# Reordering the first two blocks of the MLP up-projection, with the last token-set transposes moved to other PSUM banks and one activation part given its own buffer

A Trainium2 kernel in raw Bass, reviewed for correctness before it was run.

## The reference

~~~python
import jax, jax.numpy as jnp
from jax import lax
import numpy as np
D_MODEL = 1024
BATCH = 1
SEQ = 1024
DEPTH = 1
GRID_W = 64
MIX_WIDTH = D_MODEL
NA_HEADS = 8
NA_HEAD_DIM = 64
NA_WIDTH = NA_HEADS * NA_HEAD_DIM
NA_WIN_R = 8
NA_WIN_C = 16
NA_QCB = 16
NA_KCB = 32
NA_NCB = GRID_W // NA_QCB
HG_HEADS = 4
HG_DK = 128
HG_DV = 128
HG_FDIM = HG_HEADS * HG_DK
HG_WIDTH = HG_HEADS * HG_DV
HG_CHUNK = 64
D_FF = 4 * D_MODEL
RMS_EPS = 1e-6
SPLIT_SIZES = (NA_WIDTH, NA_WIDTH, NA_WIDTH, HG_FDIM, HG_FDIM, HG_FDIM, HG_WIDTH, HG_WIDTH)
D_IN_PROJ = 3 * NA_WIDTH + 3 * HG_FDIM + 2 * HG_WIDTH
kernel_name = "hybrid_natten_hgrn2_encoder_block"
def _rmsnorm(x, w):
    xf = x.astype(jnp.float32)
    y = xf * lax.rsqrt(jnp.mean(xf * xf, axis=-1, keepdims=True) + RMS_EPS)
    return (y * w.astype(jnp.float32)).astype(x.dtype)
def _neighbourhood_attention(qa, ka, va, qn_w, kn_w, rpb, rows):
    B, S, _ = qa.shape
    wr = min(NA_WIN_R, rows)
    def to_grid(t, w):
        t = _rmsnorm(t.reshape(B, S, NA_HEADS, NA_HEAD_DIM).astype(jnp.float32), w) if w is not None \
            else t.reshape(B, S, NA_HEADS, NA_HEAD_DIM).astype(jnp.float32)
        return t.reshape(B, rows, GRID_W, NA_HEADS, NA_HEAD_DIM).transpose(0, 3, 1, 2, 4)
    q = to_grid(qa, qn_w)
    k = to_grid(ka, kn_w)
    v = to_grid(va, None)
    qcol = np.arange(GRID_W).reshape(NA_NCB, NA_QCB)
    band_start = np.clip(np.arange(NA_NCB) * NA_QCB - NA_WIN_C // 2, 0, GRID_W - NA_KCB)
    band_cols = band_start[:, None] + np.arange(NA_KCB)[None, :]
    col_start = np.clip(qcol - NA_WIN_C // 2, 0, GRID_W - NA_WIN_C)
    kc = band_cols[:, None, :]
    col_mask = (kc >= col_start[..., None]) & (kc < col_start[..., None] + NA_WIN_C)
    col_idx = np.clip(kc - qcol[..., None] + NA_WIN_C - 1, 0, 2 * NA_WIN_C - 2)
    k_band = k[:, :, :, band_cols]
    v_band = v[:, :, :, band_cols]
    q_blk = jnp.moveaxis(q.reshape(B, NA_HEADS, rows, NA_NCB, NA_QCB, NA_HEAD_DIM), 2, 0)
    rpb_cols = rpb.astype(jnp.float32)[:, :, col_idx]
    mask = jnp.asarray(col_mask)[:, :, None, :]
    scale = NA_HEAD_DIM ** -0.5
    def row_block(inp):
        r, q_r = inp
        start = jnp.clip(r - wr // 2, 0, rows - wr)
        k_r = lax.dynamic_slice_in_dim(k_band, start, wr, axis=2)
        v_r = lax.dynamic_slice_in_dim(v_band, start, wr, axis=2)
        s = jnp.einsum('bhnqd,bhrnkd->bhnqrk', q_r, k_r) * scale
        ridx = start + jnp.arange(wr, dtype=jnp.int32) - r + NA_WIN_R - 1
        bias = jnp.transpose(rpb_cols[:, ridx], (0, 2, 3, 1, 4))
        s = jnp.where(mask, s + bias, -jnp.inf)
        p = jax.nn.softmax(s, axis=(-2, -1))
        return jnp.einsum('bhnqrk,bhrnkd->bhnqd', p, v_r)
    o = lax.map(row_block, (jnp.arange(rows, dtype=jnp.int32), q_blk))
    o = jnp.moveaxis(o, 0, 2).reshape(B, NA_HEADS, S, NA_HEAD_DIM)
    return o.transpose(0, 2, 1, 3).reshape(B, S, NA_WIDTH)
def _gla_chunk_scan(q, k, log_f, v):
    B, H, S, dk = q.shape
    dv = v.shape[-1]
    n = S // HG_CHUNK
    def chunks(t):
        return jnp.moveaxis(t.reshape(B, H, n, HG_CHUNK, t.shape[-1]), 2, 0)
    qc, kc, vc = chunks(q), chunks(k), chunks(v)
    bc = jnp.cumsum(chunks(log_f), axis=3)
    incl = jnp.tril(jnp.ones((HG_CHUNK, HG_CHUNK), dtype=bool))
    def step(state, inp):
        qi, ki, bi, vi = inp
        o_inter = jnp.einsum('bhid,bhdv->bhiv', qi * jnp.exp(bi), state)
        diff = bi[:, :, :, None, :] - bi[:, :, None, :, :]
        decay = jnp.exp(jnp.where(incl[:, :, None], diff, -jnp.inf))
        a = jnp.einsum('bhid,bhjd,bhijd->bhij', qi, ki, decay)
        o = o_inter + jnp.einsum('bhij,bhjv->bhiv', a, vi)
        b_last = bi[:, :, -1:, :]
        state = jnp.exp(b_last[:, :, 0, :])[..., None] * state + \
            jnp.einsum('bhjd,bhjv->bhdv', ki * jnp.exp(b_last - bi), vi)
        return state, o
    s0 = jnp.zeros((B, H, dk, dv), jnp.float32)
    _, o = lax.scan(step, s0, (qc, kc, bc, vc))
    return jnp.moveaxis(o, 0, 2).reshape(B, H, S, dv)
def _hgrn2_bidirectional(hq, hf_fwd, hf_bwd, hi, hg, lb_f, lb_b, gnorm_w):
    B, S, _ = hq.shape
    def heads(t, d):
        return t.reshape(B, S, HG_HEADS, d).transpose(0, 2, 1, 3)
    q = heads(hq.astype(jnp.float32), HG_DK)
    v = heads(hi.astype(jnp.float32), HG_DV)
    def gate(hf, lb):
        f = lb + (1.0 - lb) * jax.nn.sigmoid(hf.astype(jnp.float32))
        return heads(1.0 - f, HG_DK), heads(jnp.log(f), HG_DK)
    k_f, lf_f = gate(hf_fwd, lb_f)
    k_b, lf_b = gate(hf_bwd, lb_b)
    o_fwd = _gla_chunk_scan(q, k_f, lf_f, v)
    flip = lambda t: jnp.flip(t, axis=2)
    o_bwd = flip(_gla_chunk_scan(flip(q), flip(k_b), flip(lf_b), flip(v)))
    o = (o_fwd + o_bwd).transpose(0, 2, 1, 3)
    g = hg.astype(jnp.float32).reshape(B, S, HG_HEADS, HG_DV)
    o = _rmsnorm(o, gnorm_w) * jax.nn.silu(g)
    return o.reshape(B, S, HG_WIDTH)
def setup_inputs(seed: int = 0) -> dict:
    key = jax.random.key(seed)
    ks = jax.random.split(key, 14)
    f32 = jnp.float32
    nrm = lambda k, shape, s: jax.random.normal(k, shape, f32) * s
    return {
        "x": jax.random.normal(ks[0], (BATCH, SEQ, D_MODEL), f32),
        "w_in": nrm(ks[1], (DEPTH, D_MODEL, D_IN_PROJ), D_MODEL ** -0.5),
        "w_out": nrm(ks[2], (DEPTH, MIX_WIDTH, D_MODEL), MIX_WIDTH ** -0.5),
        "attn_norm_w": 1.0 + nrm(ks[3], (DEPTH, D_MODEL), 0.02),
        "mlp_norm_w": 1.0 + nrm(ks[4], (DEPTH, D_MODEL), 0.02),
        "q_norm_w": 1.0 + nrm(ks[5], (DEPTH, NA_HEAD_DIM), 0.02),
        "k_norm_w": 1.0 + nrm(ks[6], (DEPTH, NA_HEAD_DIM), 0.02),
        "rpb": nrm(ks[7], (DEPTH, NA_HEADS, 2 * NA_WIN_R - 1, 2 * NA_WIN_C - 1), 0.02),
        "hg_norm_w": 1.0 + nrm(ks[8], (DEPTH, HG_DV), 0.02),
        "lb_fwd": 1.0 + nrm(ks[9], (DEPTH + 1, HG_FDIM), 0.1),
        "lb_bwd": 1.0 + nrm(ks[10], (DEPTH + 1, HG_FDIM), 0.1),
        "w_up": nrm(ks[11], (DEPTH, D_MODEL, D_FF), D_MODEL ** -0.5),
        "w_down": nrm(ks[12], (DEPTH, D_FF, D_MODEL), D_FF ** -0.5),
    }
def reference(x, w_in, w_out, attn_norm_w, mlp_norm_w, q_norm_w, k_norm_w, rpb,
              hg_norm_w, lb_fwd, lb_bwd, w_up, w_down):
    B, S, D = x.shape
    rows = S // GRID_W
    split_idx = [int(i) for i in np.cumsum(SPLIT_SIZES)[:-1]]
    lbf_all = jnp.cumsum(jax.nn.softmax(lb_fwd.astype(jnp.float32), axis=0), axis=0)
    lbb_all = jnp.cumsum(jax.nn.softmax(lb_bwd.astype(jnp.float32), axis=0), axis=0)
    h = x
    for layer in range(DEPTH):
        u = _rmsnorm(h, attn_norm_w[layer])
        proj = jnp.einsum('bsd,de->bse', u, w_in[layer])
        qa, ka, va, hq, hff, hfb, hi, hg = jnp.split(proj, split_idx, axis=-1)
        y_na = _neighbourhood_attention(qa, ka, va, q_norm_w[layer], k_norm_w[layer], rpb[layer], rows)
        y_hg = _hgrn2_bidirectional(hq, hff, hfb, hi, hg, lbf_all[layer], lbb_all[layer], hg_norm_w[layer])
        mix = jnp.concatenate([y_na, y_hg], axis=-1).astype(h.dtype)
        h = h + jnp.einsum('bse,ed->bsd', mix, w_out[layer])
        u = _rmsnorm(h, mlp_norm_w[layer])
        a = jnp.square(jax.nn.relu(jnp.einsum('bsd,df->bsf', u, w_up[layer])))
        h = h + jnp.einsum('bsf,fd->bsd', a, w_down[layer])
    return h
_drawn_inputs = setup_inputs
def setup_inputs(seed=0):
    import zlib
    import numpy as np
    out = dict(_drawn_inputs(seed))
    spreads = {}
    factors = {'attn_norm_w': 3.204,
     'mlp_norm_w': 10.432,
     'q_norm_w': 8.0,
     'k_norm_w': 8.0,
     'rpb': 64.0,
     'hg_norm_w': 6.439}
    for name, (base, spread) in spreads.items():
        noise = np.random.default_rng([zlib.crc32(name.encode()), seed]).standard_normal(out[name].shape)
        drawn = base * np.exp(spread * noise) if base else spread * noise
        out[name] = __import__('jax').numpy.asarray(drawn.astype(out[name].dtype))
    for name, factor in factors.items():
        out[name] = (out[name] * factor).astype(out[name].dtype)
    return out
~~~

## The kernel before

This version passed the check below.

Parts that the change does not touch are left out, as marked.

~~~python
from contextlib import ExitStack
import numpy as np
import concourse.bass as bass
from concourse import mybir
F32 = mybir.dt.float32
F32R = mybir.dt.float32r
U8 = mybir.dt.uint8
I32 = mybir.dt.int32
ALU = mybir.AluOpType
ACT = mybir.ActivationFunctionType
P = 128
D = 1024
S = 1024
KT = D // P
TT = S // P
HALF = 512
NA_HEADS, NA_DIM = 8, 64
PAIRS = NA_HEADS // 2
GRID = 64
NG, NB = 4, 4
BAND = 32
BAND_START = [0, 8, 24, 32]
BAND_CLASS = [0, 1, 1, 2]
CLASS_SHIFT = [0, -8, -16]
KEY_ROW0 = [0, 0, 4, 8]
KEY_ROWS = [8, 12, 12, 8]
MASK_ROW0 = [4, 0, 0, 0]
TILE_W = [r * BAND for r in KEY_ROWS]
TILE_OFF = [0, 256, 640, 1024]
STEP_W = 1280
KG_GROUPS = [(0, 1), (0, 1, 2), (1, 2, 3), (2, 3)]
KG0 = [0, 0, 1, 2]
STEPS = PAIRS * NB
BIAS_ROWS = 28
BIAS_OFF = [0, 8 * BAND, 8 * BAND, 20 * BAND]
RPB_PITCH = 64
HG_HEADS = 4
CHUNK = 128
NCH = S // CHUNK
HALVES = [1, 2, 4, 8, 16, 32, 64]
NHALF = len(HALVES)
NLEV = NHALF + 1
EPS = 1e-6
BIG = 1e30
GATE_MIN = -41.0
RING, STAGE = 4, 2
FBLK = 2
OUT_BLOCKS = KT // FBLK
UPS = 4 * D // (2 * P)
UP_ORDER = (1, 7, 5, 6, 2, 4, 3)
UP_SEQ = [(0, 1), (0, 2), (1, 1), (1, 2), (0, 7), (1, 7), (0, 5), (1, 5), (0, 6), (0, 4), (0, 3), (1, 6), (1, 4), (1, 3)]
UP_SEQ += [(j, p) for j in range(2, UPS) for p in UP_ORDER]
UP_AT = {jp: n for n, jp in enumerate(UP_SEQ)}
SUMMED = (7, 5, 6, 3)
SUMS = {jp: sum(p in SUMMED for _, p in UP_SEQ[:n + 1]) for n, jp in enumerate(UP_SEQ)}
SETS = (1, 2, 7, 5, 3, 6, 4)
SET_BANK = (4, 5, 6, 7, 4, 5, 6, 7, 1, 5, 3, 7, 1, 5, 0, 1, 5, 0, 1, 5, 0, 1, 5, 0, 5, 0, 5, 0)
TURNED_AT = {(1, 1, 2): 8, (1, 1, 3): 9, (1, 2, 0): 10, (1, 2, 1): 11, (1, 2, 2): 12, (1, 2, 3): 13, (0, 7, 0): 14,
             (0, 7, 1): 15, (0, 7, 2): 16, (0, 7, 3): 17, (1, 7, 0): 18, (1, 7, 1): 19, (0, 5, 2): 20, (0, 5, 3): 21,
             (1, 5, 0): 22, (1, 5, 1): 23, (0, 6, 0): 24, (0, 6, 1): 25, (0, 6, 2): 26, (0, 6, 3): 27}
UP_BANK = {1: 0, 2: 0, 6: 1, 7: 2, 4: 2, 5: 3, 3: 3}
DOWNS = 4
DOWN_ORDER = (1, 5, 6, 3, 7, 2, 4)
DOWN_SUMMED = (5, 6, 7, 4)
SLOTS = 14 * DOWNS
W_SLOTS = 4
C_Q, C_K, C_V, C_HQ, C_FF, C_FB, C_HV, C_HG = [512 * i for i in range(8)]
M_HG, M_NA = 0, NHALF * P
M_END = M_NA + 3 * BIAS_ROWS * BAND
def shape_tables():
    f = np.zeros((P, 3 * P), np.float32)
    f[:, 0:P] = np.eye(P)
    for h in range(2):
        f[64 * h:64 * h + 64, P + 64 * h:P + 64 * h + 64] = 1.0 / 64
    f[:, 2 * P:] = 1.0 / P
    m = np.zeros((P, M_END), np.uint8)
    j, i = np.arange(P)[:, None], np.arange(P)[None, :]
    for n, s in enumerate(HALVES):
        m[:, n * P:(n + 1) * P] = (j // (2 * s) == i // (2 * s)) & (j // s != i // s)
    p = np.arange(P)
# ... lines 81 to 102 left out
UT_AFTER = {1: (8, 9, 10, 11), 2: (12, 13, 14, 15)}
UT_SPREAD = {(0, 3): (8, 9, 10, 11), (1, 1): (12, 13, 14, 15)}
UT_TAKEN = [(8, 9, 10, 11), (12, 13, 14, 15), (), ()]
TILES = weight_tiles()
N_IN = 32
N_TILES = len(TILES)
# ... lines 109 to 117 left out
UNITS = proj_units()
UNIT = {u: n for n, u in enumerate(UNITS)}
TILE_OF = {("in", c): n for n, (k, c) in enumerate(TILES) if k == "in"}
COL = {"q": C_Q, "k": C_K, "ff": C_FF, "fb": C_FB, "hq": C_HQ, "hg": C_HG}
BEFORE = 16 + 6
STEP_UNIT = {s: BEFORE + 1 + s for s in range(-2, 9)}
VALUE_UNITS = {10: (0, 1, 2), 11: (3, 4, 5), 12: (6, 7, 8), 13: (9, 10, 11), 14: (12, 13), 15: (14, 15)}
BANDS_BEFORE = {14: (2, 3, 4), 15: (5, 6), 16: (7, 8), 17: (9, 10, 11), 18: (12, 13, 14), 19: (15,)}
FIRST_HEAD = list(range(UNIT[("ff", 0, 0)], UNIT[("hq", 0, 1)] + 1))
PIECES = 10
# ... lines 128 to 130 left out
UNIT_STEPS = [[[_steps.pop(0) for _ in range(n)] for n in c] for c in _counts]
assert not _steps
HEAD_UNITS = [[[u for u, k in p if k == KT - 1] for p in head] for head in UNIT_STEPS]
BY_ACT = ("hv", "hq")
HEAD_PARTS = 2 * NHALF
def bank_uses(n, by_act):
    return sum((UNITS[i][0] in BY_ACT) == by_act for i in range(n + 1))
def hybrid_block(nc, x, w_in, w_out, attn_norm_w, mlp_norm_w, q_norm_w, k_norm_w, rpb, hg_norm_w,
                 lb_fwd, lb_bwd, w_up, w_down, tables, masks, out):
    ctx = ExitStack()
    with ctx:
        def sem(name):
            return ctx.enter_context(nc.semaphore(name))
# ... lines 144 to 204 left out
        BWD, FWD = 0, 1
# ... lines 206 to 250 left out
        at[0] = work
        u_tok = place("u_tok", [P, TT, D], F32)
        acts = place("acts", [P, 2, 2, FBLK, S], F32R)
        resid = place("resid", [P, TT, D], F32)
# ... lines 255 to 268 left out
        w_late = over("w_late", [P, FBLK, 2, D], F32R, first + 32768)
        abuf = over("abuf", [P, 8, HALF], F32, work + 49152)
        a_split = over("a_split", [P, 4, 2, D], F32R, first)
        a_raw = over("a_raw", [P, 4, 2, D], F32, work)[:, :, :, HALF:D]
# ... lines 273 to 281 left out
        def up_raw(j, f):
            return (stage if j % 2 == 0 else raw_b)[:, f, :]
        def up_operand(j, p):
            f, at_ = {1: (0, 0), 7: (0, 0), 6: (0, 0), 3: (0, 0), 2: (0, HALF), 5: (1, 0), 4: (1, HALF)}[p]
            return up_raw(j, f)[:, at_:at_ + HALF]
        def down_raw(sub, l, j):
            t = (stage, raw_b)[l][:, :, :] if sub % 3 == 0 else (raw_1, raw_2)[sub % 3 - 1][:, 2 * l:2 * l + 2, :]
            return t[:, :, HALF * j:HALF * j + HALF]
        def down_operand(m):
            big, s, q = m // 14, m % 14 // 2, m % 2
            l, j = {1: (0, 0), 5: (0, 0), 6: (0, 0), 4: (0, 0), 3: (1, 1), 7: (0, 1), 2: (1, 0)}[DOWN_ORDER[s]]
            return down_raw(2 * big + q, l, j)
        def down_slot(t, m):
            return t[:, (m + 2) % 4, :].rearrange("p (k c) -> p k c", k=2)
        def split_of(m, lo):
            return a_split[:, m % 4, lo, :].rearrange("p (k c) -> p k c", k=2)
        def acc_part(p, t):
            i, half = {0: (0, 0), 1: (1, 1), 2: (0, 1), 3: (0, 1), 4: (1, 1), 5: (0, 0), 6: (1, 0)}[p]
            return acc[i][:, t, HALF * half:HALF * half + HALF]
        A11, S1, S2, S4, S3, A12, A22, A21 = range(8)
        na_back = nc.alloc_sbuf_tensor_at("na_back", [P, PAIRS, S], F32, offset=work + TT * 512 * 4)
        assert max(end_attention + 8192, end_hgrn, end_mlp) <= int(nc.sbuf_usable_end), (
            end_attention, end_hgrn, end_mlp, int(nc.sbuf_usable_end))
        bank = [ctx.enter_context(nc.psum_tensor(f"bank{i}", [P, HALF], F32)) for i in range(8)]
        v_dram = [nc.dram_tensor(f"v_dram{i}", [S, 512], F32).ap() for i in range(2)]
        na_dram = nc.dram_tensor("na_dram", [PAIRS * P, S], F32).ap()
        h_dram = nc.dram_tensor("h_dram", [S, D], F32).ap()
        a_dram = nc.dram_tensor("a_dram", [UPS * 7 * P, HALF], F32).ap()
        tab_load = sem("tab_load")
        norm_load = sem("norm_load")
        c_load = sem("c_load")
        x_load = [sem(f"x_load{t}") for t in range(TT)]
        w_load = [sem(f"w_load{i}") for i in range(STAGE)]
        w_split = sem("w_split")
        w_used = sem("w_used")
        act_own = sem("act_own")
        dve_own = sem("dve_own")
        sq_done = sem("sq_done")
        u_ready = sem("u_ready")
        uT_done = sem("uT_done")
        uT_act = sem("uT_act")
# ... lines 323 to 373 left out
        y_hi = sem("y_hi")
        y_lo = sem("y_lo")
        t13_sum = sem("t13_sum")
        t2_sum = sem("t2_sum")
# ... lines 378 to 384 left out
        p1_kept = sem("p1_kept")
        u2_done = sem("u2_done")
        u3_done = sem("u3_done")
        c11_taken = sem("c11_taken")
        c22_taken = sem("c22_taken")
        c21_taken = sem("c21_taken")
        c12_taken = sem("c12_taken")
        rect = sem("rect")
        squared = {a: sem(f"squared{a}") for a in (A11, A12, A21, A22)}
        a_sum = sem("a_sum")
        a_store = [sem(f"a_store{i}") for i in range(7)]
        acc_load = [sem(f"acc_load{i}") for i in range(2)]
        v_raw = [[sem(f"v_raw{i}{l}") for l in range(2)] for i in range(3)]
# ... lines 398 to 420 left out
        def slot_freed(m):
            if m < 4:
                return up_used, 7 * UPS - 6 + 2 * m
            return down_used, m - 3
        def sums_of(m):
            return 8 * (m // 14) + sum(DOWN_ORDER[i // 2] in DOWN_SUMMED for i in range(m % 14 + 1))
        CONSTS = 16 * 9
        FIRST_QK = UNIT[("q", 0, 0)]
# ... lines 429 to 465 left out
        def _(sp):
# ... lines 467 to 481 left out
            h_v_ = h_dram.rearrange("(t p) d -> t p d", p=P)
            a_v = a_dram.rearrange("(j s p) c -> j s p c", s=7, p=P)
            def load_bias_window(p):
                if p >= 1:
# ... lines 486 to 536 left out
                    sp.dma_start(dst.rearrange("p (k c) -> p k c", k=KT),
                                 w_in_v[:, :, where:where + P]).then_inc(w_load[n % STAGE], 16)
                else:
                    sp.dma_start(dst, w_out_v[where]).then_inc(w_load[n % STAGE], 16)
            def load_up(j):
                for f in range(2):
                    if j == 0:
                        sp.wait_ge(w_split, 2 * (N_TILES - 1 + f))
                    elif j == 1:
                        sp.wait_ge(down_done, 16)
                    else:
                        sp.wait_ge(x_lo, UP_AT[(j - 2, (3, 4)[f])] + 1)
                    col = (2 * j + f) * P
                    sp.dma_start(up_raw(j, f).rearrange("p (k c) -> p k c", k=KT),
                                 w_up_v[:, :, col:col + P]).then_inc(x_raw[2 * (j % 2) + f], 16)
            def store_acts(j, i):
                if i in (A11, A12, A22):
                    sp.wait_ge(squared[i], j + 1)
                else:
                    sp.wait_ge(a_sum, 4 * j + {S1: 1, S3: 2, S2: 3, S4: 4}[i])
                sp.dma_start(a_v[j, i], abuf[:, i, :]).then_inc(a_store[i], 16)
            def load_down(sub, halves=(0, 1)):
                for l in halves:
                    if sub == 0:
                        j = UPS - 2 + l
                        sp.wait_ge(x_lo, max(UP_AT[(j, 3)], UP_AT[(j, 4)]) + 1)
                    elif sub == 1:
                        sp.wait_ge(up_used, UP_AT[(UPS - 1, 7)] + 1)
                    elif sub == 2:
                        sp.wait_ge(up_used, UP_AT[(UPS - 1, 5)] + 1)
                    else:
                        big, q = divmod(sub - 3, 2)
                        sp.wait_ge(v_lo_done, 14 * big + 12 + q + 1)
                    t = (stage, raw_b)[l][:, :, :] if sub % 3 == 0 else (raw_1, raw_2)[sub % 3 - 1][:, 2 * l:2 * l + 2, :]
                    sp.dma_start(t, w_down_v[sub, l]).then_inc(v_raw[sub % 3][l], 16)
            def load_acts(m):
                big, s, q = m // 14, m % 14 // 2, m % 2
                j = 4 * big + 2 * q
                if m < 4:
                    sp.wait_ge(y_turned, 28)
                else:
                    sp.wait_ge(b_lo, m - 3)
                sp.wait_ge(a_store[s], 16 * (j + 2))
                sp.dma_start(a_raw[:, m % 4, :, :],
                             a_v[j:j + 2, s].rearrange("k p c -> p k c")).then_inc(b_raw[m % 4], 16)
            def load_acc(i):
                sp.wait_ge(up_used, UP_AT[(UPS - 1, (2, 3)[i])] + 1)
                sp.wait_ge(h_store, 16 * TT)
                sp.dma_start(acc[i][:, :, :], h_v_[4 * i:4 * i + 4].rearrange("t p d -> p t d")).then_inc(acc_load[i], 16)
# ... lines 586 to 588 left out
            for t in range(TT):
                sp.wait_ge(added, 32 + 2 * t + 2)
                sp.dma_start(h_v_[t], resid[:, t, :]).then_inc(h_store, 16)
            for j in range(UPS - 1):
                if j + 2 < UPS:
                    load_up(j + 2)
                if j == UPS - 2:
                    load_down(0, (0,))
                    for m in range(4):
                        load_acts(m)
                for i in (A22, A11, A12):
                    store_acts(j, i)
                if j == UPS - 2:
                    load_down(0, (1,))
                for i in (S1, S3, S2, S4):
                    store_acts(j, i)
            load_down(1)
            load_acc(0)
            for i in (A22, A11, A12):
                store_acts(UPS - 1, i)
            load_acc(1)
            load_down(2)
            for m in range(4, SLOTS):
                if m == 6:
                    for i in (S1, S3, S2, S4):
                        store_acts(UPS - 1, i)
                big, at_ = divmod(m - 16, 14)
                if big >= 0 and at_ < 2 and 3 + 2 * big + at_ < 2 * DOWNS:
# ... lines 617 to 624 left out
            for i in range(7):
                sp.wait_ge(a_store[i], 16 * UPS)
            sp.wait_ge(out_store, 16 * TT)
            sp.wait_ge(v_stored[0], 32 * 8)
# ... lines 629 to 631 left out
        def _(pool):
# ... lines 633 to 662 left out
            def up_sum(n):
                j, p = UP_SEQ[n]
                here = up_operand(j, p)
                if p == 7:
# ... lines 667 to 669 left out
                elif p == 5:
                    pool.wait_ge(x_sum, SUMS[(j, 7)])
                    pool.tensor_tensor(here, here, up_operand(j, 4), ALU.add).then_inc(x_sum, 1)
                elif p == 6:
                    pool.wait_ge(x_lo, UP_AT[(j, 7)] + 1)
# ... lines 675 to 678 left out
            def up_lo(n):
                pool.wait_ge(x_hi, n + 1)
                pool.tensor_tensor(ring_part(w_lo, n), up_operand(*UP_SEQ[n]), ring_part(w_hi, n).bitcast(F32), ALU.subtract).then_inc(x_lo, 1)
            def token_sums(t):
                pool.wait_ge(u_ready, TT + 4 + t + 1)
                pool.wait_ge(y_turned, 4)
                low, high = u_tok[:, t, 0:HALF], u_tok[:, 4 + t, 0:HALF]
                pool.tensor_tensor(low, high, low, ALU.subtract).then_inc(t13_sum, 1)
                pool.wait_ge(t13_sum, 2 * t + 1)
                pool.tensor_tensor(high, u_tok[:, 4 + t, HALF:D], high, ALU.subtract).then_inc(t13_sum, 1)
            for n in range(4):
                up_lo(n)
# ... lines 691 to 696 left out
            up_lo(5)
            for n in range(6, 7 * UPS):
                up_sum(n)
                up_lo(n)
# ... lines 701 to 705 left out
        def _(act):
# ... lines 707 to 711 left out
            def rms(norm, t):
                if norm == 0:
                    src, scratch = x_tok, vs[:, :, :, :].rearrange("p a b c -> p (a b c)")
                else:
                    src, scratch = resid, u_tok[:, t, :]
                step(act.activation(scratch, src[:, t, :], ACT.Square, accum_out=ssq[:, norm, t:t + 1]))
                step(act.activation(rstd[:, norm, t:t + 1], ssq[:, norm, t:t + 1], ACT.Ln,
                                    scale=1.0 / D, bias=eps_col[:, 0:1]))
# ... lines 720 to 775 left out
            def qk_square(n):
                act.wait_ge(proj_done, n + 1)
                if n > FIRST_QK:
                    act.wait_ge(qk_mean, n - FIRST_QK)
                act.activation(qk_t[:, 0, :], bank[n % 2][:, :], ACT.Square).then_inc(qk_sq, 1)
            def qk_root(n):
                act.wait_ge(qk_mean, n - FIRST_QK + 1)
# ... lines 783 to 851 left out
            def head_squares(h):
                for part in range(2):
                    act.wait_ge(o_done, 2 * h + part + 1)
                    if h:
                        act.wait_ge(o_norm, 2 * h)
                    act.activation(tmp[:, part, :], bank[6 + part][:, :], ACT.Square).then_inc(o_sq, 1)
            def head_roots(h):
                for part in range(2):
# ... lines 860 to 862 left out
            def mixer_hi(b):
# ... lines 864 to 870 left out
                for f in range(FBLK):
# ... lines 872 to 874 left out
                    else:
                        act.activation(dst, mixer_tile(FBLK * b + f), ACT.Copy).then_inc(m_hi, 1)
            def take_set(g):
                act.wait_ge(y_turned, g + 1)
                if SETS[g // 4] == 5:
                    act.wait_ge(h_store, 16 * TT)
                if SETS[g // 4] == 4:
                    act.wait_ge(t4_sum, 4)
                act.activation(set_part(SETS[g // 4], 0, g % 4), bank[SET_BANK[g]][:, :], ACT.Copy).then_inc(y_hi, 1)
            def up_weights(n):
                j, p = UP_SEQ[n]
                if p in SUMMED:
                    act.wait_ge(x_sum, SUMS[(j, p)])
                else:
                    act.wait_ge(x_raw[2 * (j % 2) + (p == 4)], 16 * (j // 2 + 1))
                act.wait_ge(*up_freed(n))
                act.activation(ring_part(w_hi, n), up_operand(j, p), ACT.Copy).then_inc(x_hi, 1)
            def keep_p1(j):
                act.wait_ge(up_done, UP_AT[(j, 1)] + 1)
                if j >= 2:
                    act.wait_ge(c22_taken, j - 1)
                act.activation(s1[:, j % 2, :], bank[4 * (j % 2)][:, :], ACT.Copy).then_inc(p1_kept, 1)
            rects = [0]
            def take_c11(j):
                act.wait_ge(up_done, UP_AT[(j, 2)] + 1)
                if j:
                    act.wait_ge(a_store[A11], 16 * j)
                    act.wait_ge(a_sum, 4 * j - 2)
                act.activation(abuf[:, A11, :], bank[4 * (j % 2)][:, :], ACT.Relu).then_inc(c11_taken, 1)
                act.wait_ge(c11_taken, j + 1)
                act.activation(abuf[:, A11, :], abuf[:, A11, :], ACT.Square).then_inc(squared[A11], 1)
            def square(j, i):
                act.wait_ge({A22: c22_taken, A12: c21_taken, A21: c12_taken}[i], j + 1)
                act.activation(abuf[:, i, :], abuf[:, i, :], ACT.Relu).then_inc(rect, 1)
                rects[0] += 1
                act.wait_ge(rect, rects[0])
                act.activation(abuf[:, i, :], abuf[:, i, :], ACT.Square).then_inc(squared[i], 1)
            def down_weights(m):
                big, s, q = m // 14, m % 14 // 2, m % 2
                sub = 2 * big + q
                if DOWN_ORDER[s] in DOWN_SUMMED:
                    act.wait_ge(v_sum, sums_of(m))
                else:
                    act.wait_ge(v_raw[sub % 3][int(DOWN_ORDER[s] != 1)], 16 * (sub // 3 + 1))
                act.wait_ge(*slot_freed(m))
                act.activation(down_slot(w_hi, m), down_operand(m), ACT.Copy).then_inc(v_hi_done, 1)
            def down_acts(m):
                act.wait_ge(b_raw[m % 4], 16 * (m // 4 + 1))
                if m < 4:
                    act.wait_ge(up_used, UP_AT[(UPS - 1, 1 if m < 2 else 6)] + 1)
                else:
                    act.wait_ge(down_used, m - 3)
                act.activation(split_of(m, 0), a_raw[:, m % 4, :, :], ACT.Copy).then_inc(b_hi, 1)
            act.preload_act_table_set("natural_log_exp_and_others")
            act.wait_ge(ready_cols, 2)
            for t in range(TT):
                if t == 4:
# ... lines 932 to 1008 left out
            for n in range(4):
                up_weights(n)
            for t in range(TT):
                act.wait_ge(added, 32 + 2 * t + 2)
                rms(1, t)
                for g in {4: range(4), 5: range(4, 8)}.get(t, ()):
                    take_set(g)
            keep_p1(0)
            up_weights(4)
            up_weights(5)
            take_c11(0)
            take_set(8)
            take_set(9)
            keep_p1(1)
            for g in range(10, 16):
                take_set(g)
            up_weights(6)
            up_weights(7)
            for g in range(16, 20):
                take_set(g)
            up_weights(8)
            up_weights(9)
            for g in range(20, 24):
                take_set(g)
            up_weights(10)
            up_weights(11)
            for g in range(24, 28):
                take_set(g)
            up_weights(12)
            up_weights(13)
            up_weights(14)
            up_weights(15)
            square(0, A22)
            up_weights(16)
            square(0, A12)
            up_weights(17)
            square(0, A21)
            up_weights(18)
            take_c11(1)
            square(1, A22)
            up_weights(19)
            square(1, A12)
            up_weights(20)
            for j in range(2, UPS):
                square(j - 1, A21)
                keep_p1(j)
                for k in range(7):
                    if j + 1 < UPS:
                        up_weights(7 * (j + 1) + k)
                    if j + 1 == UPS and k == 1:
                        down_weights(0)
                        down_acts(0)
                    if j + 1 == UPS and k == 2:
                        down_acts(1)
                    if k == 3:
                        square(j, A22)
                    if k == 4:
                        take_c11(j)
                        if j + 1 == UPS:
                            down_weights(1)
                    if k == 5:
                        square(j, A12)
            square(UPS - 1, A21)
            for m in range(2, SLOTS):
                down_weights(m)
                down_acts(m)
        @block.vector
        def _(dve):
# ... lines 1077 to 1081 left out
            def normalise_tokens(norm, t):
# ... lines 1083 to 1085 left out
                else:
                    dve.wait_ge(row_load, 16)
                    dve.scalar_tensor_tensor(u_tok[:, t, :], resid[:, t, :], rstd[:, 1, t:t + 1], w_row[:, :],
                                             ALU.mult, ALU.mult).then_inc(u_ready, 1)
            def take_set(g):
                dve.wait_ge(y_hi, g + 1)
                if SETS[g // 4] == 3:
                    dve.wait_ge(h_store, 16 * TT)
                p, k = SETS[g // 4], g % 4
                dve.tensor_tensor(set_part(p, 1, k), bank[SET_BANK[g]][:, :], set_part(p, 0, k).bitcast(F32),
                                  ALU.subtract).then_inc(y_lo, 1)
            def take_uT(norm, n):
                k, half = n % KT, n // KT
# ... lines 1099 to 1171 left out
            def mask_scores(s, g):
# ... lines 1173 to 1179 left out
                dve.tensor_tensor_reduce(probs[:, s % 2, TILE_OFF[g]:TILE_OFF[g] + w], bank[2 + i % 2][:, 0:w],
                                         bias[:, :, :].rearrange("p r c -> p (r c)")[:, BIAS_OFF[g]:BIAS_OFF[g] + w],
                                         1.0, 3e38, ALU.add, ALU.min, s_min[:, i:i + 1]).then_inc(masked, 1)
            def normalise_probs(s, g0):
                i = NG * s + g0
# ... lines 1185 to 1195 left out
            def both_keys(h):
                dve.wait_ge(unit_act, act_hands(UNIT[("fb", h, 1)]) + 3)
                if h:
                    dve.wait_ge(*level_done(h - 1, 0, 1))
                dve.tensor_tensor(k_both[:, :], near(0), far(h), ALU.add).then_inc(k_summed, 1)
            def first_queries(h):
                dve.wait_ge(*freed(UNIT[("hq", h, 1)]))
# ... lines 1203 to 1242 left out
            def chain_states(h):
# ... lines 1244 to 1246 left out
                for d in range(2):
                    for j in range(2):
                        chunks = (((0, 1, 2, 3), (4, 5, 6)), ((7, 6, 5, 4), (3, 2, 1)))[d][j]
                        dve.wait_ge(upd_done, 4 * h + 2 * d + j + 1)
                        for k, c in enumerate(chunks):
# ... lines 1252 to 1255 left out
                            else:
                                last = state[:, d, c - 1 if d == 0 else c, :]
                                ins = dve.scalar_tensor_tensor(dst, last, chunk_decay(1 - d, c), src, ALU.mult, ALU.add)
                            if k < len(chunks) - 1:
                                step(ins)
# ... lines 1261 to 1298 left out
            dve.wait_ge(lb_exp, 1)
            step(dve.tensor_scalar(lb[:, :, :], lb[:, :, :], BIG, 1.0, ALU.min, ALU.add))
            step(dve.reciprocal(lb[:, :, :], lb[:, :, :]))
            step(dve.tensor_scalar(lb_rest[:, :, :], lb[:, :, :], -1.0, 1.0, ALU.mult, ALU.add))
            step(dve.tensor_scalar(lb_neg[:, :, :], lb[:, :, :], 1.0, None, ALU.subtract))
            dve.tensor_scalar(qk_w[:, 0:1], qk_w[:, 0:1], -float(NA_DIM) ** -0.5, None, ALU.mult).then_inc(params, 1)
# ... lines 1305 to 1361 left out
            def add_bank(i, bank0):
                t, half = divmod(i, 2)
                r = resid[:, t, half * HALF:half * HALF + HALF]
                dve.tensor_tensor(r, r, out_bank(i, bank0)[:, :], ALU.add).then_inc(added, 1)
            for n in range(3 * 2 * TT):
                i = n % (2 * TT)
# ... lines 1368 to 1372 left out
                if n >= 16:
                    dve.wait_ge(added, n - 15)
                add_bank(i, 0)
                if n >= 34 and i % 2 == 0:
                    normalise_tokens(1, i // 2 - 1)
                for g in {41: (0, 1), 42: (2, 3), 43: (4, 5), 44: (6, 7)}.get(n, ()):
                    take_set(g)
            normalise_tokens(1, TT - 1)
            for g in range(8, 16):
                take_set(g)
            dve.wait_ge(y_turned, 16)
            for t in range(4):
                low = u_tok[:, t, 0:HALF]
                dve.tensor_tensor(low, u_tok[:, 4 + t, HALF:D], low, ALU.subtract).then_inc(t2_sum, 1)
            for g in range(16, 20):
                take_set(g)
            for t in range(4):
                dve.wait_ge(t2_sum, t + 1)
                high = u_tok[:, t, HALF:D]
                dve.tensor_tensor(high, high, u_tok[:, t, 0:HALF], ALU.subtract).then_inc(t4_sum, 1)
            for g in range(20, 28):
                take_set(g)
            def up_results(j):
                b = [bank[4 * (j % 2) + i] for i in range(4)]
                dve.wait_ge(up_done, UP_AT[(j, 6)] + 1)
                dve.wait_ge(p1_kept, j + 1)
                dve.tensor_tensor(u2[:, j % 2, :], s1[:, j % 2, :], b[1][:, :], ALU.add).then_inc(u2_done, 1)
                dve.wait_ge(u2_done, j + 1)
                u3 = s1[:, j % 2, :]
                dve.tensor_tensor(u3, u2[:, j % 2, :], b[2][:, :], ALU.add).then_inc(u3_done, 1)
                dve.wait_ge(u3_done, j + 1)
                if j:
                    dve.wait_ge(a_store[A22], 16 * j)
                dve.tensor_tensor(abuf[:, A22, :], u3, b[3][:, :], ALU.add).then_inc(c22_taken, 1)
            def up_last_results(j):
                b = [bank[4 * (j % 2) + i] for i in range(4)]
                dve.wait_ge(up_done, UP_AT[(j, 4)] + 1)
                if j:
                    dve.wait_ge(a_store[A12], 16 * j)
                dve.tensor_tensor(abuf[:, A12, :], u2[:, j % 2, :], b[2][:, :], ALU.add).then_inc(c21_taken, 1)
                dve.wait_ge(up_done, UP_AT[(j, 3)] + 1)
                dve.tensor_tensor(abuf[:, A21, :], u2[:, j % 2, :], b[3][:, :], ALU.add).then_inc(c12_taken, 1)
            def act_sums(j):
                a = [abuf[:, i, :] for i in range(8)]
                for i in (A11, A12, A21, A22):
                    dve.wait_ge(squared[i], j + 1)
                if j:
                    for i in (S1, S3, S2, S4):
                        dve.wait_ge(a_store[i], 16 * j)
                dve.tensor_tensor(a[S1], a[A21], a[A22], ALU.add).then_inc(a_sum, 1)
                dve.tensor_tensor(a[S3], a[A11], a[A21], ALU.subtract).then_inc(a_sum, 1)
                dve.wait_ge(a_sum, 4 * j + 2)
                dve.tensor_tensor(a[S2], a[A22], a[S3], ALU.subtract).then_inc(a_sum, 1)
                dve.wait_ge(a_sum, 4 * j + 3)
                dve.tensor_tensor(a[S4], a[A12], a[S2], ALU.subtract).then_inc(a_sum, 1)
            def down_weights(m):
                big, s, q = m // 14, m % 14 // 2, m % 2
                sub = 2 * big + q
                here = down_operand(m)
                b12, b21, b22 = down_raw(sub, 0, 1), down_raw(sub, 1, 0), down_raw(sub, 1, 1)
                if DOWN_ORDER[s] == 5:
                    dve.wait_ge(v_lo_done, m - 1)
                    dve.tensor_tensor(here, b12, here, ALU.subtract).then_inc(v_sum, 1)
                elif DOWN_ORDER[s] == 6:
                    dve.wait_ge(v_raw[sub % 3][1], 16 * (sub // 3 + 1))
                    dve.wait_ge(v_lo_done, m - 1)
                    dve.tensor_tensor(here, b22, here, ALU.subtract).then_inc(v_sum, 1)
                elif DOWN_ORDER[s] == 7:
                    dve.wait_ge(v_sum, sums_of(m) - 4)
                    dve.tensor_tensor(here, b22, here, ALU.subtract).then_inc(v_sum, 1)
                elif DOWN_ORDER[s] == 4:
                    dve.wait_ge(v_lo_done, m - 1)
                    dve.tensor_tensor(here, b21, here, ALU.subtract).then_inc(v_sum, 1)
                dve.wait_ge(v_hi_done, m + 1)
                dve.tensor_tensor(down_slot(w_lo, m), here, down_slot(w_hi, m).bitcast(F32),
                                   ALU.subtract).then_inc(v_lo_done, 1)
            up_results(0)
            up_last_results(0)
            act_sums(0)
            for j in range(1, UPS):
                if j == UPS - 1:
                    down_weights(0)
                up_results(j)
                if j == UPS - 1:
                    down_weights(1)
                up_last_results(j)
                act_sums(j)
            for m in range(0, SLOTS, 2):
                for n in (m + 2, m + 3):
                    if n < SLOTS:
                        down_weights(n)
                big, s = m // 14, m % 14 // 2
                for t in range(4):
                    n = 28 * big + 4 * s + t
                    if big == 0 and t == 0 and s < 2:
                        dve.wait_ge(acc_load[s], 16)
                    dve.wait_ge(prod_done, n + 1)
                    if n >= 4:
                        dve.wait_ge(summed, n - 3)
                    r = acc_part(s, t)
                    dve.tensor_tensor(r, r, bank[4 * (DOWN_ORDER[s] in (5, 3, 2)) + t][:, :], ALU.add).then_inc(summed, 1)
        @block.tensor
        def _(pe):
# ... lines 1476 to 1483 left out
                b = uT_bank(n)
                if n >= 4:
                    pe.wait_ge(uT_dve, n - 3)
                pe.wait_ge(u_ready, 4 * half + 4)
                for t in range(4):
                    ins = pe.transpose(b[:, P * t:P * t + P], x_tok[:, 4 * half + t, P * k:P * k + P], ident)
                ins.then_inc(uT_done, 1)
            def turn_set(g):
                p, k = SETS[g // 4], g % 4
                t0, col = {1: (0, 0), 2: (0, HALF), 7: (4, 0), 5: (0, 0), 3: (4, HALF), 6: (0, 0), 4: (0, HALF)}[p]
                if p in (1, 2):
                    pe.wait_ge(u_ready, TT + 4)
                elif p == 3:
                    pe.wait_ge(u_ready, TT + 8)
                elif p == 6:
                    pe.wait_ge(t2_sum, 4)
                elif p == 4:
                    pe.wait_ge(t4_sum, 4)
                else:
                    pe.wait_ge(t13_sum, 8)
                before = [i for i in range(g) if SET_BANK[i] == SET_BANK[g]]
                if before:
                    pe.wait_ge(y_lo, before[-1] + 1)
                elif SET_BANK[g] == 0:
                    pe.wait_ge(c11_taken, 1)
                elif SET_BANK[g] < 4:
                    pe.wait_ge(added, 48)
                for t in range(4):
                    at_ = col + P * k
                    ins = pe.transpose(bank[SET_BANK[g]][:, P * t:P * t + P], u_tok[:, t0 + t, at_:at_ + P], ident)
                ins.then_inc(y_turned, 1)
            def projection(n, ks=range(KT)):
                kind, what, part = UNITS[n]
                if n >= 2 and ks[0] == 0:
                    pe.wait_ge(*freed(n - 2))
                b = bank[n % 2]
                done = 0
                if n:
                    k1, _, p1 = UNITS[n - 1]
                    done = 2 * (p1 == TT - 1) if k1 in ("v", "hv") else int(p1 == 1)
                if kind in ("v", "hv"):
# ... lines 1525 to 1731 left out
                            first.then_inc(w_used, finished)
                        pe.matmul(dst, a[0], w[1], start=False, stop=False)
                        ins = pe.matmul(dst, a[1], w[0], start=False, stop=stop)
                ins.then_inc(down_done, 1)
            for n, blocks in enumerate(((0,), (1,), (2, 3))):
                pe.wait_ge(w_split, 2 * (N_IN + FBLK * (blocks[-1] + 1)))
                pe.wait_ge(m_lo, FBLK * (blocks[-1] + 1))
                for i in range(2 * TT):
                    if n == 0 and i == 2:
                        pe.wait_ge(*freed(len(UNITS) - 1))
                    if n == 0 and i == 1:
                        head_means(HG_HEADS - 1)
                    add_product(i, blocks, (1, FBLK, FBLK)[n] if i == 0 else 0, max(16 * n + i - 3, 0))
                    for g in {(2, 9): (0, 1), (2, 10): (2, 3), (2, 11): (4, 5), (2, 12): (6, 7)}.get((n, i), ()):
                        turn_set(g)
            def up_product(n):
                j, p = UP_SEQ[n]
                pe.wait_ge(x_lo, n + 1)
                if j < 2:
                    pe.wait_ge(y_lo, 4 * SETS.index(p) + 4)
                if p == 2:
                    pe.wait_ge(p1_kept, j + 1)
                elif p == 4:
                    pe.wait_ge(u3_done, j + 1)
                elif p == 3:
                    pe.wait_ge(c22_taken, j + 1)
                elif j >= 2:
                    pe.wait_ge({1: c11_taken, 6: u2_done, 7: c21_taken, 5: c12_taken}[p], j - 1)
                elif j == 0:
                    pe.wait_ge(added, 48 - (p == 1))
                dst = bank[4 * (j % 2) + UP_BANK[p]][:, :]
                for k in range(4):
                    w = [ring_part(t, n)[:, P * k:P * k + P] for t in ring]
                    u = [set_part(p, x_, k) for x_ in range(2)]
                    first = pe.matmul(dst, w[0], u[0], start=k == 0 and p in (1, 5, 6, 7), stop=False, skip_group_check=True)
                    if k == 0:
                        first.then_inc(*((up_used, 1) if n else (w_used, 2 * FBLK)))
                    pe.matmul(dst, w[0], u[1], start=False, stop=False, skip_group_check=True)
                    ins = pe.matmul(dst, w[1], u[0], start=False, stop=k == 3, skip_group_check=True)
                    if k == 3:
                        ins.then_inc(up_done, 1)
                    if (j, p, k) in TURNED_AT:
                        turn_set(TURNED_AT[(j, p, k)])
            for n in range(7 * UPS):
                up_product(n)
            for m in range(SLOTS):
# ... lines 1778 to 1781 left out
                for t in range(4):
                    if q == 0:
# ... lines 1784 to 1787 left out
                        else:
                            pe.wait_ge((c11_taken, u2_done, c21_taken, c12_taken)[t], UPS - 1 + s)
                    dst = bank[4 * chain + t][:, :]
                    for k in range(2):
# ... lines 1792 to 1801 left out
_INS = ["x", "w_in", "w_out", "attn_norm_w", "mlp_norm_w", "q_norm_w", "k_norm_w", "rpb", "hg_norm_w",
        "lb_fwd", "lb_bwd", "w_up", "w_down"]
def kernel(**inputs):
# ... lines 1805 to 1816 left out
    for name, a in data.items():
        arrays[f"in_{name}"] = a
        args.append(nc.dram_tensor(f"in_{name}", a.shape, _mybir.dt.from_np(a.dtype), kind="ExternalInput").ap())
    out = nc.dram_tensor("out_0", (1, S, D), F32, kind="ExternalOutput").ap()
# ... lines 1821 to 1824 left out
~~~

## The change

The change runs product 6 of block 1 directly after product 6 of block 0, so the vector engine can finish C22 of both blocks before the remaining products arrive. The last two set transposes move to banks 0 and 1, with the last one reusing bank 1 once block 0's product 6 has been added. Block 1's A22 goes to a free piece of `u_tok`, so it need not wait for block 0's A22 to be stored. The scalar and vector programs are reordered to match.

~~~diff
--- before.py
+++ after.py
@@ -47,18 +47,18 @@
 FBLK = 2
 OUT_BLOCKS = KT // FBLK
 UPS = 4 * D // (2 * P)
 UP_ORDER = (1, 7, 5, 6, 2, 4, 3)
-UP_SEQ = [(0, 1), (0, 2), (1, 1), (1, 2), (0, 7), (1, 7), (0, 5), (1, 5), (0, 6), (0, 4), (0, 3), (1, 6), (1, 4), (1, 3)]
+UP_SEQ = [(0, 1), (0, 2), (1, 1), (1, 2), (0, 7), (1, 7), (0, 5), (1, 5), (0, 6), (1, 6), (0, 4), (0, 3), (1, 4), (1, 3)]
 UP_SEQ += [(j, p) for j in range(2, UPS) for p in UP_ORDER]
 UP_AT = {jp: n for n, jp in enumerate(UP_SEQ)}
 SUMMED = (7, 5, 6, 3)
 SUMS = {jp: sum(p in SUMMED for _, p in UP_SEQ[:n + 1]) for n, jp in enumerate(UP_SEQ)}
 SETS = (1, 2, 7, 5, 3, 6, 4)
-SET_BANK = (4, 5, 6, 7, 4, 5, 6, 7, 1, 5, 3, 7, 1, 5, 0, 1, 5, 0, 1, 5, 0, 1, 5, 0, 5, 0, 5, 0)
+SET_BANK = (4, 5, 6, 7, 4, 5, 6, 7, 1, 5, 3, 7, 1, 5, 0, 1, 5, 0, 1, 5, 0, 1, 5, 0, 5, 0, 0, 1)
 TURNED_AT = {(1, 1, 2): 8, (1, 1, 3): 9, (1, 2, 0): 10, (1, 2, 1): 11, (1, 2, 2): 12, (1, 2, 3): 13, (0, 7, 0): 14,
              (0, 7, 1): 15, (0, 7, 2): 16, (0, 7, 3): 17, (1, 7, 0): 18, (1, 7, 1): 19, (0, 5, 2): 20, (0, 5, 3): 21,
-             (1, 5, 0): 22, (1, 5, 1): 23, (0, 6, 0): 24, (0, 6, 1): 25, (0, 6, 2): 26, (0, 6, 3): 27}
+             (1, 5, 0): 22, (1, 5, 1): 23, (0, 6, 0): 24, (0, 6, 1): 25, (1, 6, 0): 26, (1, 6, 2): 27}
 UP_BANK = {1: 0, 2: 0, 6: 1, 7: 2, 4: 2, 5: 3, 3: 3}
 DOWNS = 4
 DOWN_ORDER = (1, 5, 6, 3, 7, 2, 4)
 DOWN_SUMMED = (5, 6, 7, 4)
@@ -298,8 +298,10 @@
         def acc_part(p, t):
             i, half = {0: (0, 0), 1: (1, 1), 2: (0, 1), 3: (0, 1), 4: (1, 1), 5: (0, 0), 6: (1, 0)}[p]
             return acc[i][:, t, HALF * half:HALF * half + HALF]
         A11, S1, S2, S4, S3, A12, A22, A21 = range(8)
+        def act_part(j, i):
+            return u_tok[:, TT - 1, HALF:D] if (j, i) == (1, A22) else abuf[:, i, :]
         na_back = nc.alloc_sbuf_tensor_at("na_back", [P, PAIRS, S], F32, offset=work + TT * 512 * 4)
         assert max(end_attention + 8192, end_hgrn, end_mlp) <= int(nc.sbuf_usable_end), (
             end_attention, end_hgrn, end_mlp, int(nc.sbuf_usable_end))
         bank = [ctx.enter_context(nc.psum_tensor(f"bank{i}", [P, HALF], F32)) for i in range(8)]
@@ -553,9 +555,9 @@
                 if i in (A11, A12, A22):
                     sp.wait_ge(squared[i], j + 1)
                 else:
                     sp.wait_ge(a_sum, 4 * j + {S1: 1, S3: 2, S2: 3, S4: 4}[i])
-                sp.dma_start(a_v[j, i], abuf[:, i, :]).then_inc(a_store[i], 16)
+                sp.dma_start(a_v[j, i], act_part(j, i)).then_inc(a_store[i], 16)
             def load_down(sub, halves=(0, 1)):
                 for l in halves:
                     if sub == 0:
                         j = UPS - 2 + l
@@ -904,12 +906,12 @@
                 act.wait_ge(c11_taken, j + 1)
                 act.activation(abuf[:, A11, :], abuf[:, A11, :], ACT.Square).then_inc(squared[A11], 1)
             def square(j, i):
                 act.wait_ge({A22: c22_taken, A12: c21_taken, A21: c12_taken}[i], j + 1)
-                act.activation(abuf[:, i, :], abuf[:, i, :], ACT.Relu).then_inc(rect, 1)
+                act.activation(act_part(j, i), act_part(j, i), ACT.Relu).then_inc(rect, 1)
                 rects[0] += 1
                 act.wait_ge(rect, rects[0])
-                act.activation(abuf[:, i, :], abuf[:, i, :], ACT.Square).then_inc(squared[i], 1)
+                act.activation(act_part(j, i), act_part(j, i), ACT.Square).then_inc(squared[i], 1)
             def down_weights(m):
                 big, s, q = m // 14, m % 14 // 2, m % 2
                 sub = 2 * big + q
                 if DOWN_ORDER[s] in DOWN_SUMMED:
@@ -1031,22 +1033,23 @@
             for g in range(20, 24):
                 take_set(g)
             up_weights(10)
             up_weights(11)
-            for g in range(24, 28):
+            for g in range(24, 27):
                 take_set(g)
             up_weights(12)
             up_weights(13)
+            take_set(27)
             up_weights(14)
             up_weights(15)
             square(0, A22)
             up_weights(16)
+            square(1, A22)
+            up_weights(17)
             square(0, A12)
-            up_weights(17)
+            up_weights(18)
             square(0, A21)
-            up_weights(18)
             take_c11(1)
-            square(1, A22)
             up_weights(19)
             square(1, A12)
             up_weights(20)
             for j in range(2, UPS):
@@ -1389,9 +1392,9 @@
             for t in range(4):
                 dve.wait_ge(t2_sum, t + 1)
                 high = u_tok[:, t, HALF:D]
                 dve.tensor_tensor(high, high, u_tok[:, t, 0:HALF], ALU.subtract).then_inc(t4_sum, 1)
-            for g in range(20, 28):
+            for g in range(20, 27):
                 take_set(g)
             def up_results(j):
                 b = [bank[4 * (j % 2) + i] for i in range(4)]
                 dve.wait_ge(up_done, UP_AT[(j, 6)] + 1)
@@ -1400,11 +1403,11 @@
                 dve.wait_ge(u2_done, j + 1)
                 u3 = s1[:, j % 2, :]
                 dve.tensor_tensor(u3, u2[:, j % 2, :], b[2][:, :], ALU.add).then_inc(u3_done, 1)
                 dve.wait_ge(u3_done, j + 1)
-                if j:
+                if j >= 2:
                     dve.wait_ge(a_store[A22], 16 * j)
-                dve.tensor_tensor(abuf[:, A22, :], u3, b[3][:, :], ALU.add).then_inc(c22_taken, 1)
+                dve.tensor_tensor(act_part(j, A22), u3, b[3][:, :], ALU.add).then_inc(c22_taken, 1)
             def up_last_results(j):
                 b = [bank[4 * (j % 2) + i] for i in range(4)]
                 dve.wait_ge(up_done, UP_AT[(j, 4)] + 1)
                 if j:
@@ -1412,9 +1415,9 @@
                 dve.tensor_tensor(abuf[:, A12, :], u2[:, j % 2, :], b[2][:, :], ALU.add).then_inc(c21_taken, 1)
                 dve.wait_ge(up_done, UP_AT[(j, 3)] + 1)
                 dve.tensor_tensor(abuf[:, A21, :], u2[:, j % 2, :], b[3][:, :], ALU.add).then_inc(c12_taken, 1)
             def act_sums(j):
-                a = [abuf[:, i, :] for i in range(8)]
+                a = [act_part(j, i) for i in range(8)]
                 for i in (A11, A12, A21, A22):
                     dve.wait_ge(squared[i], j + 1)
                 if j:
                     for i in (S1, S3, S2, S4):
@@ -1446,11 +1449,15 @@
                 dve.wait_ge(v_hi_done, m + 1)
                 dve.tensor_tensor(down_slot(w_lo, m), here, down_slot(w_hi, m).bitcast(F32),
                                    ALU.subtract).then_inc(v_lo_done, 1)
             up_results(0)
+            take_set(27)
+            up_results(1)
             up_last_results(0)
             act_sums(0)
-            for j in range(1, UPS):
+            up_last_results(1)
+            act_sums(1)
+            for j in range(2, UPS):
                 if j == UPS - 1:
                     down_weights(0)
                 up_results(j)
                 if j == UPS - 1:
@@ -1500,8 +1507,10 @@
                 elif p == 4:
                     pe.wait_ge(t4_sum, 4)
                 else:
                     pe.wait_ge(t13_sum, 8)
+                if g == 27:
+                    pe.wait_ge(u2_done, 1)
                 before = [i for i in range(g) if SET_BANK[i] == SET_BANK[g]]
                 if before:
                     pe.wait_ge(y_lo, before[-1] + 1)
                 elif SET_BANK[g] == 0:
@@ -1748,8 +1757,10 @@
                 j, p = UP_SEQ[n]
                 pe.wait_ge(x_lo, n + 1)
                 if j < 2:
                     pe.wait_ge(y_lo, 4 * SETS.index(p) + 4)
+                if (j, p) == (1, 6):
+                    pe.wait_ge(y_lo, 25)
                 if p == 2:
                     pe.wait_ge(p1_kept, j + 1)
                 elif p == 4:
                     pe.wait_ge(u3_done, j + 1)
~~~

## The check

The check is the build for the chip, then a run in the instruction-level simulator with its race detector on. The run must end, and the outputs must be finite and agree with the reference within bounds. The ways it can end:

A. it passes
B. a data race: two accesses to the same memory (SBUF, PSUM or DRAM) that nothing orders, a PSUM bank conflict among them
C. a semaphore race: a wait that different increments can meet, or an increment or clear that is not ordered with a wait and can change what the wait sees
D. deadlock or hang: instructions wait on each other for ever, whether the build finds the cycle, the simulator stops, or the run times out
E. NaN or inf turns up in an output or on the way
F. wrong values: finite, but they differ from the reference by more than the check allows
G. a read of memory that was never written or still holds another tile's data, or an access out of bounds
H. the build refuses the kernel: no space, an operand or instruction that the hardware rules do not allow, or a check of the builder such as low-precision accumulation
I. the chip stops the program with an error

## The review, before the run

**Bank 5.** Product `(1, 6)` writes bank 5 at n=9, earlier than before. Turns 22 and 24 also use bank 5. The new `pe.wait_ge(y_lo, 25)` covers set part 24, and DVE's `y_lo` follows ACT's `y_hi`, so both readers are done. Parts 26 and 27 do not use this bank.

**Bank 0.** Turn 26 follows turn 25 in bank 0, and `before[-1] + 1` gives `y_lo >= 26`. The next writer is `(2, 1)`. It comes after `(0, 4)`, which waits for `y_lo >= 28`.

**Bank 1.** Turn 27 overwrites the result of `(0, 6)`. Only the U2 add reads that result, and `pe.wait_ge(u2_done, 1)` orders the two. `(2, 6)` comes later, again behind `y_lo >= 28`.

**Deadlock.**
- PE stops inside `(1, 6)` at k=2 for `u2_done`. DVE gets there after `take_set(26)`, whose turn is at k=0 of the same product. `up_results(0)` needs `up_done >= 9` and `p1_kept >= 1`, both already met.
- ACT issues `up_weights(12)` and `(13)` before `take_set(27)`. A four-deep weight ring would make 13 wait on product 10, which itself waits for `y_lo >= 28`, and that would be a cycle.
- `slot_freed` rules this out. Its thresholds 106, 108, 110 and 112 free one full slot per two products, which means eight half-slots. `up_weights(13)` then needs about `up_used >= 6`.
- `square(1, A22)` needs `c22_taken >= 2`, hence `up_done >= 10` and part 27, both earlier in ACT's program.
- `up_weights(17)` to `(20)` need products 10 to 13 started. Their waits `u3_done` and `c22_taken` are met by the two early `up_results` calls.

**Weights.** `UP_AT` and `SUMS` are recomputed. `load_up(2)` now waits for `x_lo` 12 and 11, after the last readers of each raw half. Pool's sum for `(1, 6)` waits for `x_lo >= 6`.

**New home of A22 for block 1.**
- `u_tok[:, 7, HALF:D]` is last read by turns 16–19, by Pool's sums (behind PE's `t13_sum` wait) and by DVE's own t2 sums. All precede `take_set(27)`.
- `a_raw` covers the same bytes, but is loaded only at trip 14. Before that, DVE waits for `a_store[A22] >= 32` at block 2, and SP then waits on later `a_sum` values, so store and reload are ordered.
- No set can live in those columns, because `a_raw` is filled while sets are still in use.
- `act_part` is used consistently in the store, the squares, the C22 add and the sums.

**Semaphores.** Two A22 stores may now be in flight on one semaphore. The Trainium skill's page "DMA: Bandwidth & Descriptors" warns of partial counts from two such DMAs. No wait for 16 remains; the first is for 32, which needs both complete. `c22_taken`, `u2_done` and `squared` each keep one incrementing engine, in block order, and `rect` keeps one incrementing engine.

**Double buffers.** `s1` and `u2` are indexed by `j % 2`, so `up_results(1)` does not disturb `u2[:, 0]`. `keep_p1(2)` waits for `c22_taken >= 1`.

**Least trusted place.** `act_sums(0)` now runs directly into `up_last_results(1)`.
- S4 reads `abuf[:, A12, :]`, and the next DVE instruction writes it. The waits between them are `up_done >= 13` and `a_store[A12] >= 16`. Neither follows from S4, and nothing on DVE waits for `a_sum >= 4` there.
- Previously `u2_done` and `u3_done` of block 1 lay between.
- This is write-after-read on one in-order engine. The skill's "VectorE: DVE Perf Modes" page reports stale data for read-after-write only. In-order streaming should finish the earlier reads first.
- The kernel does guard some such cases explicitly, for example with `t13_sum`, so a strict detector could object.
- S1 and S3 reading A21 are covered by `a_sum >= 2`.

**Numerics and shapes.** The sums, operands and `[P, HALF]` shapes are unchanged. `(0, 4)` and `(0, 3)` still accumulate onto intact banks 2 and 3.

A 0.57, B 0.29, C 0.03, D 0.05, E 0.01, F 0.03, G 0.01, H 0.01, I 0.00

Forecast: A

## The result

The version failed with a data race.

~~~text
RaceCondition: Single-core race (core 0)
WRITE(abuf_122) without proper synchronization with prior op READ(abuf_122) which is DVE instruction #854, but this WRITE is only synchronized with DVE instructions through #853.
Prior Instruction I-5740 : DVE TensorTensor wait:S[a_sum]>=3 out=[dt.float32@abuf_122_set+1536:[[4096, 128], [1, 512]]] in=[dt.float32@abuf_122_set+2560:[[4096, 128], [1, 512]], dt.float32@abuf_122_set+1024:[[4096, 128], [1, 512]]] op=AluOpType.subtract  update:S[a_sum]++1
Current Instruction I-5743 : DVE TensorTensor wait:S[a_store5]>=16 out=[dt.float32@abuf_122_set+2560:[[4096, 128], [1, 512]]] in=[dt.float32@u2_118_set+512:[[1024, 128], [1, 512]], dt.float32@bank6_set:[[512, 128], [1, 512]]] op=AluOpType.add  update:S[c21_taken]++1
~~~

## The repair

A later version passed the same check. Against the failing version:

~~~diff
--- before.py
+++ after.py
@@ -1406,18 +1406,19 @@
                 dve.wait_ge(u3_done, j + 1)
                 if j >= 2:
                     dve.wait_ge(a_store[A22], 16 * j)
                 dve.tensor_tensor(act_part(j, A22), u3, b[3][:, :], ALU.add).then_inc(c22_taken, 1)
             def up_last_results(j):
                 b = [bank[4 * (j % 2) + i] for i in range(4)]
                 dve.wait_ge(up_done, UP_AT[(j, 4)] + 1)
                 if j:
                     dve.wait_ge(a_store[A12], 16 * j)
+                    dve.wait_ge(a_sum, 4 * j)
                 dve.tensor_tensor(abuf[:, A12, :], u2[:, j % 2, :], b[2][:, :], ALU.add).then_inc(c21_taken, 1)
                 dve.wait_ge(up_done, UP_AT[(j, 3)] + 1)
                 dve.tensor_tensor(abuf[:, A21, :], u2[:, j % 2, :], b[3][:, :], ALU.add).then_inc(c12_taken, 1)
             def act_sums(j):
                 a = [act_part(j, i) for i in range(8)]
                 for i in (A11, A12, A21, A22):
                     dve.wait_ge(squared[i], j + 1)
                 if j:
                     for i in (S1, S3, S2, S4):
~~~

## Why

**The pair.** Both operations run on DVE and touch block 0's A12, which sits in `abuf`.
- The tensor `abuf` has eight parts of 512 columns, numbered by `A11, S1, S2, S4, S3, A12, A22, A21 = range(8)`.
- The prior instruction writes at column 1536, which is part 3, S4. It reads column 2560 (part 5, A12) and column 1024 (part 2, S2). Its wait is `a_sum` at least 3. That is the last line of `act_sums(0)`: `dve.tensor_tensor(a[S4], a[A12], a[S2], ALU.subtract).then_inc(a_sum, 1)`.
- The current instruction writes column 2560 (A12). It reads `u2` at column 512 and bank 6, and waits for `a_store5` at 16. That is `up_last_results(1)`: `dve.tensor_tensor(abuf[:, A12, :], u2[:, j % 2, :], b[2][:, :], ALU.add).then_inc(c21_taken, 1)`.

**Why nothing orders them.** S4 waits for `a_sum` at 3, so DVE knows that the S2 subtract is finished. This fits the tool's "only synchronized with DVE instructions through #853". S4's own completion is the fourth increment of `a_sum`, and no wait before the A12 write depends on it.
- `up_done` at `UP_AT[(1, 4)] + 1` is 13. It shows that PE finished its product, which waits for nothing that follows S4.
- `a_store[A12]` at 16 shows that block 0's A12 has been stored. That store's own wait is for `squared[A12]`, which does not follow from S4.

**Why the earlier version passed.** There the loop began at 1, so `up_results(1)` stood between `act_sums(0)` and `up_last_results(1)`. It issued the U2 add after S4 and then waited for `u2_done` at 2, and likewise for `u3_done`. The most direct reading is that a wait on the completion of a later DVE instruction also covered S4. The change moved `up_results(1)` ahead of `up_last_results(0)`, and the order it had supplied went with it.

Only block 1 is affected. For every j from 2 on, `up_results(j)` still runs between `act_sums(j - 1)` and `up_last_results(j)`. The following A21 write was already covered, because S1 and S3 are its DVE readers and S2 waits for `a_sum` at 2.

**The repair.** One line does it: `dve.wait_ge(a_sum, 4 * j)` before the A12 write. For j = 1 it waits for 4. Only DVE increments `a_sum`, four times per block, and the fourth increment of block 0 is S4's. The write therefore starts after the read is complete. This is a real ordering and does not merely silence the check.

It cannot deadlock, since `act_sums(j - 1)` comes earlier in the same program. For j of 2 and more it looks redundant, because the waits in `up_results(j)` already cover S4. The repair holds no other line.

The reassigned banks, the new place for block 1's A22, the extra `y_lo` and `u2_done` waits on PE and the ACT reordering play no part in the race. The repaired version keeps all of them and passes.

**Not settled.** No run shows whether the failing version would have given wrong numbers. No run is shown of a version with the old DVE order and the rest of the change.

## On a chip

Nothing shown settles whether a chip would be harmed. The Trainium skill's page "VectorE: DVE Perf Modes" measures stale data for a same-engine read after a write with no semaphore, but reports nothing for a write after a read. Both instructions walk the same 512 columns on one in-order engine, so harm looks unlikely, but that is inference.

## The review in hindsight

The review found the exact pair and still forecast A, giving B 0.29. It wrote of S4's read and the A12 write that the waits between them do not follow from S4, and that "Previously `u2_done` and `u3_done` of block 1 lay between". That was the whole fault.

The statement "This is write-after-read on one in-order engine" was true, and nothing shown refutes "In-order streaming should finish the earlier reads first." The step that went wrong was to let them settle the forecast, as if the race detector granted the order of one engine's program for this hazard, although the review itself noted that "a strict detector could object". The check asks for proven order, whatever the silicon would do.

The kernel itself spoke against that assumption. In DVE's `down_weights`, `dve.wait_ge(v_lo_done, m - 1)` stands before product 5 overwrites `here`. DVE itself increments `v_lo_done`, and the earlier DVE subtract only read `here`, so that wait serves a same-engine write after a read.

The `t13_sum` wait cited in the review is another such case: the second Pool instruction writes `high`, which the first only read. A kernel that spends waits on such pairs suggests what its check demands. With no wait at the new pair, B was the better forecast.

## What to carry to other kernels

When a block of instructions is moved out from between two others, list the waits it contained and ask which hazards they ordered as a by-product. Check write-after-read on one engine as well: this race detector refused it here, where no wait followed from the completion of the reader. The cure used here is a wait on the semaphore that the reader itself increments; check for that trip that the count cannot be reached without that reader's increment, and check every other reader too.
